# A change to a kernel

A Trainium2 kernel in Tile for eight cores. Each change is traced through the code before it is run; then its result is given, and at the end why.

## The inputs

From the reference program:

~~~python
D_MODEL = 1024
BATCH = 1
SEQ = 256
DEPTH = 2
N_MIXERS = 2
N_POOL_LAYERS = (DEPTH + 1) // 2
N_MOBA_LAYERS = DEPTH // 2
POOL_WINDOWS = (2, 4, 8, 16)
N_POOL_GROUPS = len(POOL_WINDOWS)
POOL_GROUP = D_MODEL // N_POOL_GROUPS
HEAD_DIM = 64
N_HEADS = D_MODEL // HEAD_DIM
MOBA_BLOCK = 256
MOBA_TOPK = 3
Q_CHUNK = 128
NUM_BUCKETS = 32
MAX_DISTANCE = 1024
D_FF = 4 * D_MODEL
EPS = 1e-6
DEPTH_2 = 1
D_CONV = 1024
CONV_K = 31
D_RNN = 1280
LRU_HEADS = 16
LRU_BLOCK = D_RNN // LRU_HEADS
LRU_CONV_K = 4
LRU_C = 8.0
D_FF_2 = ((int(math.ceil(8 * D_MODEL / 3)) + 255) // 256) * 256
IN_SPLITS = (2 * D_CONV, D_RNN, D_RNN, D_MODEL, D_MODEL)
D_IN = sum(IN_SPLITS)
_drawn_inputs = setup_float32
def setup_float32(seed=0):
    out = dict(first_inputs(seed))
    for name, value in second_inputs(seed + 1).items():
        if name != "x":
            out[name + "_2"] = value
    return out
def setup_float32(seed=0):
    import zlib
    import numpy as np
    out = dict(_drawn_inputs(seed))
    spreads = {}
    factors = {'norm_mix': 7.384,
     'norm_mlp': 3.835,
     'pool_scale': 3.608,
     'norm1_g_2': 4.959,
     'b_in_2': 3.388,
     'conv_dw_b_2': 12.495,
     'conv_ln_g_2': 142.965,
     'conv_ln_b_2': 132.477,
     'conv_b_out_2': 92.867,
     'lru_conv_b_2': 12.586,
     'lru_ba_2': 55.546,
     'lru_bx_2': 46.045,
     'norm2_g_2': 17.816,
     'norm_f_g_2': 23.239}
    for name, (base, spread) in spreads.items():
        noise = np.random.default_rng([zlib.crc32(name.encode()), seed]).standard_normal(out[name].shape)
        drawn = base * np.exp(spread * noise) if base else spread * noise
        out[name] = __import__('jax').numpy.asarray(drawn.astype(out[name].dtype))
    for name, factor in factors.items():
        out[name] = (out[name] * factor).astype(out[name].dtype)
    return out
def setup_inputs():
    return {k: jnp.asarray(v).astype(jnp.bfloat16) for k, v in setup_float32(0).items()}
~~~

## The kernel

This version passes the check below. Parts that the changes do not touch are left out, as marked.

~~~python
import math
import numpy as np
import ml_dtypes
import concourse.bass as bass
from concourse import mybir
A = mybir.AluOpType
AF = mybir.ActivationFunctionType
AX = mybir.AxisListType
BF = mybir.dt.bfloat16
F32 = mybir.dt.float32
FH = mybir.dt.float16
G8 = [list(range(8))]
ALL = ("core_a", "core_b", "hbm")
EPS = 1e-6
# ... lines 15 to 73 left out
def kernel(tc, ins, outs):
    nc = tc.nc
    V, S, T, P = nc.vector, nc.scalar, nc.tensor, nc.gpsimd
    out = outs[0]
    from contextlib import ExitStack
    with ExitStack() as es:
        wp = es.enter_context(tc.tile_pool(name="w", bufs=1))
        ap = es.enter_context(tc.tile_pool(name="a", bufs=1))
        psp = es.enter_context(tc.tile_pool(name="ps", bufs=1, space=bass.MemoryType.PSUM))
        es.enter_context(tc.manual_schedule(engines={mybir.EngineType.PE, mybir.EngineType.Activation, mybir.EngineType.SP, mybir.EngineType.DVE, mybir.EngineType.Pool}))
        pid = nc.partition_id()
        def wt(name, shape, dt=BF, tag=None):
            return wp.tile(shape, dt, name=name, tag=tag or name, bufs=1)
        def at(name, shape, dt=BF, tag=None, bufs=1):
            if tag is None:
                return ap.tile(shape, dt, name=name)
            return ap.tile(shape, dt, name=name, tag=tag, bufs=bufs)
        def mmps(name, shape=None, dt=F32):
            return psp.tile(shape or [128, 512], dt, name=name, tag="mm", bufs=4)
        def accps(name, shape=None, dt=F32):
            return psp.tile(shape or [128, 256], dt, name=name, tag="acc", bufs=2)
        def stps(name, shape=None, dt=F32):
            return psp.tile(shape or [128, 256], dt, name=name, tag="st", bufs=2)
        gate = [None]
        def ld(o, i, eng=None):
            if not isinstance(i, bass.AP):
                i = i[:]
            d = (eng or nc.sync).dma_start(out=o, in_=i)
            if eng is None and gate[0] is not None:
                tc.add_manual_dep(d.ins, gate[0].ins.name, mybir.DependencyInfo(mybir.DependencyClass.Sync, mybir.DependencyReason.DATA), reason="load after")
                gate[0] = None
            return d
        cst_d = nc.inline_tensor(_bf(_cst()), name="cst_c")
        oneh_d = nc.inline_tensor(_bf(_onehot()), name="oneh_c")
        seld = nc.inline_tensor(np.tile(np.where(np.arange(16) % 2 == 0, EPS, 1.0).astype(np.float32)[:, None], (1, 128)), name="sel_c")
        stA = at("stA", [32, 128])
        stB = at("stB", [64, 128])
        stC = at("stC", [32, 80])
        where = {}
        fill = {id(stA): 0, id(stB): 0, id(stC): 0}
        def vec(st, name, src, n, eng=None):
            p0 = fill[id(st)]
            where[name] = (st, p0)
            ld(st[p0:p0 + n, :], src, eng)
            fill[id(st)] = p0 + n
# ... lines 119 to 124 left out
        fill[id(st0)] = fill[id(stS)] = fill[id(stL)] = 0
# ... lines 126 to 128 left out
        vec(st0, "c", ins["c"][0].rearrange("(f p) -> f p", p=128), 8)
        ld(x_sb[:], xr[:, :, bass.ds((pid // 2) * 256, 256)], nc.scalar)
        ld(cst[:], cst_d[bass.ds(pid // 2, 1)].rearrange("g p n -> p (g n)"))
        vec(st0, "cown", ins["c"][:, bass.ds(pid * 128, 128)], 1, nc.scalar)
        V.memset(wz[:], 0.0)
        V.memset(stA[:], 0.0)
        V.memset(stB[:], 0.0)
        V.memset(stC[:], 0.0)
        wmA = wt("wmA", [128, 3, 1024], tag="s13")
        ld(wmA[:, 0:2, :], ins["w_mod"][0, bass.ds(pid * 128, 128), 2048:4096].rearrange("p (j n) -> p j n", j=2))
        ld(wmA[:, 2, :], ins["w_mod"][0, bass.ds(pid * 128, 128), 4096:5120])
        dact = at("dact", [1, 1], F32)
        S.activation(out=dact[:], in_=wz[0:1, 0:1], func=AF.Exp)
        wpool = wt("wpool", [128, 2, 128])
        ld(wpool[:], ins["w_pool"][0, 0].rearrange("(k p) n -> p k n", p=128))
        wm0 = ins["w_mod"][0]
        wsc1 = wt("wsc1", [128, 8, 256], tag="s4")
        ld(wsc1[:], wm0.rearrange("(k p) n -> p k n", p=128)[:, :, bass.ds(1024 + (pid // 2) * 256, 256)])
        vec(stS, "bsc1g", ins["b_mod"][0, bass.ds(1024 + (pid // 2) * 256, 256)].rearrange("(f p) -> f p", p=128), 2, nc.scalar)
# ... lines 148 to 159 stand in the diff
        V.memset(ones_b[:], 1.0)
        ones8 = at("ones8", [8, 128], F32)
        V.memset(ones8[:], 1.0)
        epsc = at("epsc", [128, 1], F32)
# ... lines 164 to 166 left out
        GAT = "R p f -> S p R f"
        A2A = "R p S f -> S p R f"
        ROW = "R p f -> S (R p) f"
        class Block:
# ... lines 171 to 175 left out
            def send(self, key, src, kind, pat):
                d, sem = self.dst[key], self.cc.sems[self.at[key]]
                n = self.cc.remote_dma_broadcast_einops(d[:], src[:], remote_sem=sem, **{kind: pat})
                self.cc.wait_inc(sem, n, acquire=[d[:]])
                self.left -= 1
                if self.left == 0:
                    self.cm.__exit__(None, None, None)
        def u_tiles(nm, f16, n=1):
            out = {}
            for h in range(2):
                w = 130 if (h == 0 and f16) else 128
                out[f"U{h}"] = at(f"U{nm}{h}", [128, 8, w], FH if f16 else BF, tag=f"U{h}", bufs=2)
                out[f"R{h}"] = at(f"R{nm}{h}", [8 * n, 128], F32, tag=f"R{n}{h}", bufs=2)
            return out
        def h_tiles(nm, dt=FH, tag="rcv"):
            return {f"{tag}{h}": at(f"{tag}{nm}{h}", [128, 8, 128], dt, tag=f"{tag}{h}") for h in range(2)}
        blk = [None]
        def open_block(**dst):
            blk[0] = Block(**dst)
        open_block(ssq=at("SSQ", [128, 8, 2], F32), modA=at("mrA", [128, 8, 3], F32), **u_tiles("m0", True))
        nw_ = [0]
        def warm(n, w=512):
            if n <= 0:
                return
            nw_[0] += 1
            d = mmps(f"dum{nw_[0]}")
            for _ in range(n):
                T.matmul(d[:, 0:w], wz[:, 0:128], wz[:, 0:w], start=True, stop=True)
        vt_ = {}
        def turn(st, n, w):
            ps = stps(f"vps{len(vt_)}", [w, n], BF)
            T.transpose(ps[:], st[:], ident[0:n, 0:n])
            v = at(f"vecs{len(vt_)}", [w, n], F32)
            V.tensor_copy(out=v[:], in_=ps[:])
            vt_[id(st)] = v
        def vv(name, i=0, n=1):
            st, p0 = where[name]
            return vt_[id(st)][:, p0 + i:p0 + i + n]
        v8 = vv
        def modpart(nm, w, nj):
            ps = stps(f"mp{nm}", [128, 8 * nj])
            for s in range(8):
                for j in range(nj):
                    c = s * nj + j
                    T.matmul(ps[:, c:c + 1], w[:, j, s * 128:(s + 1) * 128], cact[:, 8:9], start=True, stop=True)
            snd = at(f"ms{nm}", [128, 8, nj], F32)
            g = V.tensor_copy(out=snd[:], in_=ps[:].rearrange("p (s j) -> p s j", s=8))
            return (blk[0].dst["mod" + nm[0]], snd), g
        def modsum(nm, rcv, b, nj):
            m = at(f"mo{nm}", [128, nj], F32)
            V.tensor_reduce(out=m[:], in_=rcv[:].rearrange("p r j -> p j r"), op=A.add, axis=AX.X)
            V.tensor_tensor(out=m[:], in0=m[:], in1=b, op=A.add)
            return m
        def scale_of(nm, sc, g):
            m = at(nm, [128, 1], F32)
            V.scalar_tensor_tensor(out=m[:], in0=sc, scalar=1.0, in1=g, op0=A.add, op1=A.mult)
            return m[:]
        wu, wd = [], []
        def load_up(l, c, k):
            if c == 0 and k == 0:
                wu.append(wt(f"wu{l}", [128, 8, 512]))
            cs, ks = slice(c * 256, c * 256 + 256), slice(k * 4, k * 4 + 4)
            return ld(wu[l][:, ks, cs], ins["w_up"][l].rearrange("(k p) n -> p k n", p=128)[:, ks, cs])
        def load_down(l, k, n=2):
            if k == 0:
                wd.append(wt(f"wd{l}", [128, 4, 1024]))
            return ld(wd[l][:, k:k + n, :], ins["w_down"][l].rearrange("(k p) n -> p k n", p=128)[:, k:k + n, :])
        warm(3)
# ... lines 244 to 246 left out
        V.tensor_copy(out=xo[:], in_=x_sb[:, :, bass.ds((pid % 2) * 128, 128)])
        for h in range(2):
            V.scalar_tensor_tensor(out=junk[:, h, :], in0=xo[:, h, :], scalar=1.0, in1=xo[:, h, :], op0=A.mult, op1=A.mult, accum_out=ssq[:, h:h + 1])
        blk[0].send("ssq", ssq, "repeat", GAT)
        P.memset(relb[32:33, :], -1e30)
        vec(stA, "bmod", ins["b_mod"][:].rearrange("l (j d) -> (l j) d", j=6)[:, bass.ds(pid * 128, 128)], 12, nc.gpsimd)
        vec(stA, "pscale", ins["pool_scale"], 1, nc.gpsimd)
        vec(stA, "nmlp", ins["norm_mlp"], 2, nc.gpsimd)
        vec(stA, "nmix", ins["norm_mix"][:, bass.ds(pid * 128, 128)], 2, nc.gpsimd)
        ld(relb[0:32, :], ins["rel_bias"], nc.gpsimd)
        ld(oneh[:], oneh_d[:], nc.gpsimd)
        vec(stL, "lam", ins["lru_lambda_2"][0].rearrange("(h p) -> h p", p=80), 2, nc.gpsimd)
        turn(st0, 9, 128)
        warm(4)
        ce = at("ce", [128, 9], F32)
        S.activation(out=ce[:], in_=vv("c", 0, 9), func=AF.Exp, scale=-1.0)
        V.tensor_scalar(out=ce[:], in0=ce[:], scalar1=1.0, scalar2=None, op0=A.add)
        V.reciprocal(out=ce[:], in_=ce[:])
        cact = at("cact", [128, 9], FH)
        V.tensor_tensor(out=cact[:], in0=ce[:], in1=vv("c", 0, 9), op=A.mult)
        S.activation(out=dact[:], in_=epsc[0:1, :], func=AF.Abs_reciprocal_sqrt)
        r0 = at("r0", [128, 2], F32)
        V.tensor_reduce(out=r0[:], in_=blk[0].dst["ssq"][:].rearrange("p r j -> p j r"), op=A.add, axis=AX.X)
        S.activation(out=r0[:], in_=r0[:], func=AF.Abs_reciprocal_sqrt, scale=1.0 / 1024, bias=epsc[:])
        turn(stS, 4, 128)
        xs = at("xs", [128, 2, 256], FH)
        for h in range(2):
            V.tensor_scalar(out=xs[:, h, :], in0=x_sb[:, h, :], scalar1=r0[:, h:h + 1], scalar2=None, op0=A.mult)
        pl = at("pl", [128, 2, 256], FH)
        plp = [mmps(f"pl{f}", [128, 256]) for f in range(2)]
# ... lines 277 to 279 left out
        V.tensor_copy(out=pl[:, 0, :], in_=plp[0][:])
        S.copy(out=pl[:, 1, :], in_=plp[1][:])
        x0ps = mmps("x0ps", [128, 256], BF)
# ... lines 283 to 285 left out
        S.copy(out=x0[:], in_=x0ps[:])
        load_up(0, 0, 0)
        load_up(0, 0, 1)
        vec(stB, "nfin", ins["norm_final"][:].unsqueeze(0), 1)
# ... lines 290 to 307 stand in the diff
        idh = at("idh", [128, 128], FH)
        V.tensor_copy(out=idh[:], in_=ident[:])
        identf = at("identf", [128, 128], F32)
        V.tensor_copy(out=identf[:], in_=ident[:])
        mps = stps("mps", [128, 2])
        for f in range(2):
            for k in range(8):
                T.matmul(mps[:, f:f + 1], wsc1[:, k, f * 128:(f + 1) * 128], cact[:, k:k + 1], start=(k == 0), stop=(k == 7))
        sc1g = at("sc1g", [128, 2], F32)
# ... lines 317 to 329 stand in the diff
                S.copy(out=eb[:], in_=ps[:])
                ebs.append(eb)
        def toeplitz_out():
            for h in range(2):
                scr = nc.dram_tensor(f"toep{h}", [128 * 513], BF)
                ld(scr[:].rearrange("(p w) -> p w", w=513)[:, 0:384], ebs[h][:])
                scrs.append(scr)
        def toeplitz_in():
            for h in range(2):
                tv = scrs[h][128:128 + 127 * 512 + 512].rearrange("(p w) -> p w", w=512)
# ... lines 340 to 346 stand in the diff
        yps = accps("yps")
        for k in range(2):
            T.matmul(yps[:], wps[:, k, :], pl[:, k, :], start=(k == 0), stop=(k == 1))
        nml64 = at("nml64", [128, 4], F32)
        V.tensor_scalar(out=nml64[:, 0:2], in0=vv("nmlp", 0, 2), scalar1=1.0 / 64, scalar2=None, op0=A.mult)
        V.tensor_scalar(out=nml64[:, 2:3], in0=vv("nmix", 1), scalar1=1.0 / 64, scalar2=None, op0=A.mult)
        class Sender:
            def __init__(self, nm, f16, sh=None, stat=None, n=1):
                self.nm, self.f16, self.sh, self.n = nm, f16, sh, n
                self.stat = ones_b if stat is None else stat
                self.U, self.R, self.u, self.sq = [None] * 2, [None] * 2, [None] * 2, [None] * 2
            def put(self, h, src, scale=None, ufrom=None, kept=None):
                nm = f"{self.nm}{h}"
                w = 130 if (h == 0 and self.f16) else 128
                u = at(f"u{nm}", [128, w], FH if self.f16 else BF, tag=f"u{h}", bufs=2)
# ... lines 362 to 364 left out
                if ufrom is not None:
                    src = ufrom(u, h)
                else:
                    self.du = V.tensor_scalar(out=u[:, 0:128], in0=src, scalar1=scale, scalar2=None, op0=A.mult)
                sq = at(f"sq{nm}", [128, 128], tag=f"sq{h}", bufs=2)
                S.activation(out=sq[:], in_=src, func=AF.Square)
                if kept is not None:
                    kept(h)
                self.u[h], self.sq[h] = u, sq
            def go(self, h, gated=None):
                nm, n = f"{self.nm}{h}", self.n
                ps = stps(f"sps{nm}", [n, 128])
                T.matmul(ps[:], self.stat[:], self.sq[h][:], start=True, stop=True)
                st = at(f"st{nm}", [n, 128], F32, tag=f"strow{n}{h}", bufs=2)
                g = V.tensor_copy(out=st[:], in_=ps[:])
                if gated is not None:
                    gate[0] = g
                    gated()
                blk[0].send(f"U{h}", self.u[h], "repeat", GAT)
                blk[0].send(f"R{h}", st, "repeat", ROW)
                self.U[h], self.R[h] = blk[0].dst[f"U{h}"], blk[0].dst[f"R{h}"]
            def rstat(self, h):
                nm = f"{self.nm}{h}"
                ps = stps(f"rps{nm}", [128, 128])
                T.matmul(ps[:], ones8[:], self.R[h][:], start=True, stop=True)
                r = at(f"r{nm}", [128, 128], F32, tag=f"rr{h}", bufs=2)
                k2 = 4096.0 if self.f16 else 1.0
                S.activation(out=r[:], in_=ps[:], func=AF.Abs_reciprocal_sqrt, scale=1.0 / 1024 / k2, bias=(epsk if self.f16 else epsc)[:])
                return r
        def keep(nm, h, ps):
            xn = at(f"x{nm}{h}", [128, 128], F32, tag=f"xk{h}", bufs=2)
            V.tensor_copy(out=xn[:], in_=ps)
            return xn
        def bc(r, n, p=128):
            return r[0:p, :].unsqueeze(1).to_broadcast([p, n, 128])
# ... lines 400 to 459 stand in the diff
            V.tensor_scalar(out=dg[:], in0=id64[:], scalar1=g[:], scalar2=None, op0=A.mult)
            for h in range(2):
                for k in range(8):
                    T.matmul(acc[h][:], dg[:], rcv[h][:, k, :], start=False, stop=(k == 7))
                yield h, acc[h]
        modA = modsum("A", itA[0], vv("bmod", 2, 3), 3)
        g1p = at("g1p", [128, 1], F32)
        V.tensor_tensor(out=g1p[:], in0=modA[:, 0:1], in1=vv("pscale"), op=A.mult)
        scm0 = scale_of("scm0", modA[:, 2:3], nml64[:, 0:1])
        sd = Sender("m0", True, modA[:, 1:2])
        x1 = []
        for h in range(2):
            xn = at(f"x1{h}", [128, 128], F32, tag=f"xk{h}", bufs=2)
            V.scalar_tensor_tensor(out=xn[:], in0=yps[:, hs(h)], scalar=g1p[:], in1=x0[:, hs(h)], op0=A.mult, op1=A.add)
            x1.append(xn)
            sd.put(h, xn[:], scm0)
            if h == 1:
                gate[0] = sd.du
            else:
                gate[0] = sd.du
# ... lines 480 to 486 stand in the diff
        spm = at("spm", [80, 2], F32)
        wqkv = wt("wqkv", [128, 8, 3, 128])
        wmB = wt("wmB", [128, 5, 1024], tag="s12")
        wmG = wt("wmG", [128, 2, 1024])
# ... lines 491 to 505 stand in the diff
        def partB():
            blk[0].send("modG", modpart("G0", wmG[:, 0:1, :], 1)[0][1], "rearrange", A2A)
            mB["it"], _ = modpart("B", wmB, 2)
# ... lines 509 to 514 stand in the diff
                load_qkv(2)
                toeplitz_in()
        wo = wt("wo", [128, 8, 128])
        def loads2():
            ld(wmB[:, 2:5, :], ins["w_mod"][1, bass.ds(pid * 128, 128), 2048:5120].rearrange("p (j n) -> p j n", j=3))
            ld(wo[:], ins["w_o"][0].rearrange("(k p) n -> p k n", p=128))
            load_up(1, 0, 1)
        vtz = at("vtz", [128, 2, 384], FH)
        qz = [at(f"qz{h}", [128, 2, 128], FH) for h in range(2)]
        def fill0():
            V.memset(vtz[:], 0.0)
            for h in range(2):
                V.memset(qz[h][:], 0.0)
            V.tensor_scalar(out=spa[:], in0=v8("lam", 0, 2), scalar1=-1.0, scalar2=None, op0=A.mult)
            V.tensor_tensor(out=spa[:], in0=spa[:], in1=v8("lam", 0, 2), op=A.max)
        x2 = [None, None]
        for h, ps in mlp("m0", sd, x1, vv("bmod", 5), 0, partB, gated=loads1, after=after0, fill=fill0, late=late0):
            if h == 0:
                modB = modsum("B", mB["it"][0], vv("bmod", 6, 2), 2)
                scat = scale_of("scat", modB[:, 1:2], nml64[:, 2:3])
                sd = Sender("at", True, modB[:, 0:1])
            def kept(h, ps=ps):
                x2[h] = keep("2", h, ps[:])
            sd.put(h, ps[:], scat, kept=kept)
# ... lines 539 to 544 stand in the diff
        def cd_make(eng, k0, k1):
            for k in range(k0, k1):
                eng.tensor_scalar(out=cd[:, k, :], in0=ident[:], scalar1=vv("cdw", k), scalar2=None, op0=A.mult)
        bq = at("bq", [128, 3], F32)
        qk = []
        vps_ = []
        rr = []
        q_, k_, v_ = [], [], []
        sps = []
        pe = [at("peA", [128, 2, 128], FH), at("peB", [128, 2, 256], FH)]
        nmx = [at(f"nmx{h}", [128, 2], F32) for h in range(2)]
        sm = [at(f"sm{h}", [128, 2], F32) for h in range(2)]
        def qkmm(h, mid=None):
            w = 128 if h else 130
            ps = mmps(f"qk{h}", [128, 2, w])
            for t in range(2):
                for k in range(8):
                    T.matmul(ps[:, t, :], wqkv[:, k, t, :], sd.U[h][:, k, :], start=(k == 0), stop=(k == 7))
                if t == 0 and h == 0:
                    sd.go(1, loads2)
                    open_block(**h_tiles("", FH, "O"), modC=at("mrC", [128, 8, 3], F32), **u_tiles("m1", True))
                    cd_make(P, 0, 8)
                if t == 0 and mid is not None:
                    mid()
            return ps
        def qkev(h, ps, r):
            if h == 0:
                V.tensor_scalar(out=bq[:, 0:1], in0=ps[:, 0, 128:129], scalar1=0.125, scalar2=None, op0=A.mult)
            tt = at(f"tq{h}", [128, 128], F32, tag="tv", bufs=2)
            V.tensor_tensor(out=tt[:], in0=ps[:, 0, 0:128], in1=r[:], op=A.mult)
            kk = at(f"k{h}", [128, 128], FH)
            V.tensor_tensor(out=kk[:], in0=ps[:, 1, 0:128], in1=r[:], op=A.mult)
            q = qz[h]
            for e in range(2):
                es_ = slice(e * 64, e * 64 + 64)
                V.tensor_scalar(out=q[es_, e, :], in0=tt[es_, :], scalar1=0.125, scalar2=bq[es_, 0:1], op0=A.mult, op1=A.add)
            q_.append(q)
            k_.append(kk)
        def smm(h):
            tb, n = (TbB, 256) if h else (TbA, 128)
            ps = mmps(f"sp{h}", [128, 2, n])
# ... lines 586 to 590 left out
        def vmm(h):
            w = 128 if h else 130
            ps = mmps(f"v{h}", [128, w])
            for k in range(8):
                T.matmul(ps[:], wqkv[:, k, 2, :], sd.U[h][:, k, :], start=(k == 0), stop=(k == 7))
            return ps
        def vev(h, ps, r):
            if h == 0:
                V.tensor_copy(out=bq[:, 2:3], in_=ps[:, 128:129])
            v = at(f"v{h}", [128, 128], FH)
# ... lines 601 to 606 stand in the diff
            for e in range(2):
                S.activation(out=pe[h][:, e, :], in_=ps[:, e, :], func=AF.Exp, bias=nmx[h][:, e:e + 1], accum_out=sm[h][:, e:e + 1])
        def pnorm(h):
            V.reciprocal(out=sm[h][:], in_=sm[h][:])
            for e in range(2):
                V.tensor_scalar(out=pe[h][:, e, :], in0=pe[h][:, e, :], scalar1=sm[h][:, e:e + 1], scalar2=None, op0=A.mult)
        def ptrans(h):
            n = h + 1
            ps = mmps(f"pt{h}", [128, 2 * n, 128], FH)
            for e in range(2):
                for j in range(n):
                    T.transpose(ps[:, e * n + j, :], pe[h][:, e, hs(j)], idh[:])
            pt = at(f"pt{h}", [128, 2 * n, 128], FH)
            V.tensor_copy(out=pt[:], in_=ps[:])
            return pt
        def av(h, pt):
            n = h + 1
            ps = accps(f"av{h}", [128, 128])
            todo = [(e, j) for e in range(2) for j in range(n)]
            for e, j in todo:
                T.matmul(ps[:], vtz[:, j, e * 128:e * 128 + 128], pt[:, e * n + j, :], start=((e, j) == todo[0]), stop=((e, j) == todo[-1]))
            oT = at(f"oT{h}", [128, 128], FH)
            g = V.tensor_scalar(out=oT[:], in0=ps[:], scalar1=bq[:, 2:3], scalar2=None, op0=A.add)
            return oT, g
        qkA = qkmm(0)
        rA = sd.rstat(0)
        qkev(0, qkA, rA)
        rB_ = []
# ... lines 635 to 683 stand in the diff
            V.tensor_scalar(out=xq[:], in0=x2[h][:], scalar1=scm1, scalar2=None, op0=A.mult)
            x2s.append(xq)
        ld4 = at("ld4", [80, 8, 80])
        hb8 = at("hb8", [80, 4], F32)
        hb = at("hb", [128, 4], F32)
# ... lines 689 to 711 stand in the diff
            ps = accps(f"wops{h}", [128, 128])
            for k in range(8):
                T.matmul(ps[:], wo[:, k, :], O[h][:, k, :], start=(k == 0), stop=(k == 7))
            def u_m1(u, h, ps=ps):
                sd.du = V.scalar_tensor_tensor(out=u[:, 0:128], in0=ps[:], scalar=g1s[:], in1=x2s[h][:], op0=A.mult, op1=A.add)
                xn = at(f"x3{h}", [128, 128], F32, tag=f"xk{h}", bufs=2)
                V.scalar_tensor_tensor(out=xn[:], in0=ps[:], scalar=modC[:, 0:1], in1=x2[h][:], op0=A.mult, op1=A.add)
                x3[h] = xn
                return xn[:]
            sd.put(h, None, ufrom=u_m1)
            gate[0] = sd.du
            if h == 0:
                load_up(1, 1, 1)
                warm(2)
                sd.go(0)
# ... lines 727 to 733 left out
        for nm, base, n in (("ga_", 0, 128), ("gg_", 1024, 128), ("rx", 2048, 160), ("rg", 3328, 160), ("sa", 4608, 128), ("sb", 5632, 128)):
            woff[nm], wbase[nm] = o, (base, n)
            o += n
        def load_in(nm):
            base, n = wbase[nm]
            return ld(win[:, :, woff[nm]:woff[nm] + n], wr[:, :, bass.ds(base + pid * n, n)])
        def loads3():
            load_down(1, 2)
            ld(wmG[:, 1:2, :], ins["w_mod"][1, bass.ds(pid * 128, 128), 5120:6144].unsqueeze(1))
            load_in("ga_")
            load_in("gg_")
        def late1(h, ge):
            if h == 0:
# ... lines 747 to 753 stand in the diff
        w2 = wt("w2", [128, 3, 1024], tag="s6")
        def loads4():
            load_in("rg")
            ld(wlru[:, 0:2, :], ins["lru_wa_2"][0].rearrange("h i j -> i h j"))
            ld(wlru[:, 2:4, :], ins["lru_wx_2"][0].rearrange("h i j -> i h j"))
            load_in("sa")
            load_in("sb")
            ld(wlo[:], ins["lru_w_out_2"][0].rearrange("(k p) n -> p k n", p=80))
            ld(wco[:], ins["conv_w_out_2"][0].rearrange("(k p) n -> p k n", p=128))
        def loads5():
            ld(wmx[:], ins["w_mix_out_2"][0].rearrange("(k p) n -> p k n", p=128))
            for t, nm in enumerate(("ffn_w1_2", "ffn_w3_2")):
                ld(w13[:, :, t, :], ins[nm][0].rearrange("(k p) n -> p k n", p=128))
        def loads6():
            ld(w2[:, 0:2, :], ins["ffn_w2_2"][0, 0:256].rearrange("(k p) n -> p k n", p=128))
            ld(w2[0:96, 2, :], ins["ffn_w2_2"][0, 256:352])
        load_down(1, 0)
        def after1():
            open_block(**h_tiles("m1"), modG=at("mrG1", [128, 8, 1], F32), **u_tiles("b2", False, 2))
        eps2 = at("eps2", [128, 1], F32)
        V.memset(eps2[:], EPS * EPS)
        one = at("one", [128, 1], F32)
# ... lines 776 to 781 left out
        V.tensor_scalar(out=sel1[:], in0=sel4[:], scalar1=0.5, scalar2=None, op0=A.is_lt)
        tiny = at("tiny", [128, 1], F32)
        V.memset(tiny[:], 1e-24)
        upad = at("upad", [128, 30 + 256])
        V.memset(upad[:, 0:30], 0.0)
        rxp = at("rxp", [80, 2, 3 + 256])
# ... lines 788 to 794 stand in the diff
                x4[h] = keep("4", h, ps[:])
            sd.put(h, ps[:], nfn1[:], kept=kept)
            if h == 0:
                warm(2)
                sd.go(0)
        def after2():
            sd.go(1, loads4)
            open_block(LR=at("LR", [8, 512], F32), HG0=at("HG0", [80, 8, 256]), HG1=at("HG1", [80, 8, 256]), **h_tiles("su", BF), **h_tiles("mm", BF, "O"), **u_tiles("ff", False))
        def zmm(nm, h, off, n, mid=None):
            ps = mmps(f"z{nm}{h}", [n, 2, 128])
            for j in range(2):
                for k in range(8):
                    T.matmul(ps[:, j, :], win[:, k, off + j * n:off + j * n + n], sd.U[h][:, k, :], start=(k == 0), stop=(k == 7))
                if mid is not None and j == 0:
# ... lines 809 to 811 left out
        def rtot(h):
            ps = stps(f"pe2{h}", [128, 128])
            T.matmul(ps[:], sel4[:], sd.R[h][:], start=True, stop=True)
            rt[h] = at(f"rt{h}", [128, 128], F32)
            S.activation(out=rt[h][:], in_=ps[:], func=AF.Abs_reciprocal_sqrt, scale=1.0 / 1024, bias=eps2[:])
        def zt(nm, h, ps, n):
            t = at(f"zt{nm}{h}", [n, 2, 128], F32, tag="zt", bufs=6)
            V.tensor_tensor(out=t[:], in0=ps[:], in1=bc(rt[h], 2, n), op=A.mult)
            return t
        def rxev(h, z):
            for e in range(2):
                V.tensor_scalar(out=rxp[:, e, 3 + h * 128:131 + h * 128], in0=z[:, e, :], scalar1=v8("brx", e), scalar2=None, op0=A.add)
        def gated_u(h, z):
            S.activation(out=z[:, 1, :], in_=z[:, 1, :], func=AF.Tanh, scale=0.5, bias=hb[:, 0:1])
            V.scalar_tensor_tensor(out=upad[:, 30 + h * 128:158 + h * 128], in0=z[:, 1, :], scalar=1.0, in1=z[:, 0, :], op0=A.add, op1=A.mult)
        def half_a(z):
            V.tensor_scalar(out=z[:, 0, :], in0=z[:, 0, :], scalar1=0.5, scalar2=hb[:, 3:4], op0=A.mult, op1=A.add)
# ... lines 829 to 837 left out
        S.activation(out=gd[:], in_=epsc[0:1, :], func=AF.Gelu_apprx_tanh)
        prx = zmm("rx", 1, woff["rx"], 80)
        zga.append(zt("ga", 1, pga, 128))
# ... lines 841 to 855 left out
        xps = mmps("xps", [80, 2, 256])
# ... lines 857 to 859 left out
        for e in range(2):
            S.activation(out=xbb[:, e, :], in_=xps[:, e, :], func=AF.Identity, bias=v8("lcb", e))
# ... lines 862 to 865 left out
            V.tensor_scalar(out=xbf[:, e, :], in0=xps[:, e, :], scalar1=v8("lcb", e), scalar2=None, op0=A.add)
# ... lines 867 to 899 left out
        S.activation(out=dact[:], in_=gl[0:1, 1, 255:256], func=AF.Abs_reciprocal_sqrt)
# ... lines 901 to 903 left out
        S.activation(out=sd_[:], in_=tr[:], func=AF.Abs_reciprocal_sqrt, bias=one[0:80, :])
        S.activation(out=sq_[:], in_=tr[:], func=AF.Abs_reciprocal_sqrt, bias=tiny[0:80, :])
# ... lines 906 to 913 left out
        S.activation(out=sd_[:], in_=sd_[:], func=AF.Square)
# ... lines 915 to 922 left out
        S.activation(out=tr[:], in_=sd_[:], func=AF.Identity, scale=2.0, bias=mone[0:80, :])
        V.tensor_tensor(out=sq_[:], in0=sq_[:], in1=ti[:], op=A.mult)
        V.tensor_tensor(out=sq_[:], in0=sq_[:], in1=sd_[:], op=A.mult)
# ... lines 926 to 945 left out
        S.activation(out=gd[:], in_=var[1][0:1, 0:1], func=AF.Silu)
# ... lines 947 to 969 left out
            V.scalar_tensor_tensor(out=xh[:], in0=x4[h][:], scalar=vv("nfin"), in1=r4[h][:], op0=A.mult, op1=A.mult)
# ... lines 971 to 984 left out
            V.scalar_tensor_tensor(out=zs[h][:, 0, :], in0=y[:], scalar=vv("cbo"), in1=zs[h][:, 0, :], op0=A.add, op1=A.mult)
# ... lines 986 to 989 left out
        S.activation(out=dact[:], in_=zs[1][0:1, 0, 0:1], func=AF.Abs_reciprocal_sqrt)
        warm(3)
        sd = Sender("ff", False)
# ... lines 993 to 1038 left out
        S.activation(out=gd[:], in_=r6[0:1, 0:1], func=AF.Silu)
# ... lines 1040 to 1046 left out
        V.tensor_copy(out=nfg[:], in_=nps[:])
        fr, acc = [], []
# ... lines 1049 to 1065 left out
        S.activation(out=dact[:], in_=fs[0:1, 7, 0:1], func=AF.Abs_reciprocal_sqrt)
# ... lines 1067 to 1089 left out
~~~

## The check

Each version is built for the chip and then run in the instruction-level simulator with its race detector on. The run must end, and the outputs must be finite and agree with the reference within bounds. A version can fail by a data race, a semaphore race, a deadlock, NaN or inf, wrong values, a read of memory that it has not written, or a refusal by the build. The simulator fills memory that was never written with NaN and refuses most reads of bytes that still belong to an earlier tile. Tile gives a tile its slot at its first write; tiles of one tag take their slots in the order in which the code first writes them, while other ready work may be reordered; a deadlock over slots is found when the kernel is built.

## Change 1, to the kernel above

~~~diff
--- before.py
+++ after.py
@@ -148,12 +148,6 @@
         vec(stS, "nmixg", ins["norm_mix"][0, bass.ds((pid // 2) * 256, 256)].rearrange("(f p) -> f p", p=128), 2, nc.scalar)
         relb = at("relb", [33, 2])
         oneh = at("oneh", [33, 384])
-        vec(stC, "brx", ins["b_in_2"][0, bass.ds(2048 + pid * 160, 160)].rearrange("(h p) -> h p", p=80), 2, nc.scalar)
-        vec(stC, "brg", ins["b_in_2"][0, bass.ds(3328 + pid * 160, 160)].rearrange("(h p) -> h p", p=80), 2, nc.scalar)
-        vec(stC, "lcw", ins["lru_conv_w_2"][0].rearrange("k (h p) -> (k h) p", p=80), 8, nc.scalar)
-        vec(stC, "lcb", ins["lru_conv_b_2"][0].rearrange("(h p) -> h p", p=80), 2, nc.scalar)
-        vec(stC, "lba", ins["lru_ba_2"][0].rearrange("(h p) -> h p", p=80), 2, nc.scalar)
-        vec(stC, "lbx", ins["lru_bx_2"][0].rearrange("(h p) -> h p", p=80), 2, nc.scalar)
         ident = cst[:, 512:640]
         band = cst[:, 0:512].rearrange("p (k t) -> p k t", k=2)
         ones_b = at("ones_b", [128, 1])
@@ -290,18 +284,14 @@
         vec(stB, "n1g", ins["norm1_g_2"], 1)
         vec(stB, "n2g", ins["norm2_g_2"], 1)
         vec(stB, "cdb", ins["conv_dw_b_2"], 1)
-        vec(stB, "cbo", ins["conv_b_out_2"], 1)
-        vec(stB, "lng", ins["conv_ln_g_2"], 1)
-        vec(stB, "lnb", ins["conv_ln_b_2"], 1)
-        vec(stB, "bin01", ins["b_in_2"][0, 0:2048].rearrange("(j d) -> j d", j=2)[:, bass.ds(pid * 128, 128)], 2)
-        vec(stB, "bin45", ins["b_in_2"][0, 4608:6656].rearrange("(j d) -> j d", j=2)[:, bass.ds(pid * 128, 128)], 2)
-        vec(stB, "cdw", ins["conv_dw_w_2"][0], 31)
         sel4 = at("sel4", [16, 128], F32)
-        ld(sel4[:], seld[:])
         itA, gA = modpart("A", wmA, 3)
         gate[0] = gA
         load_up(0, 1, 0)
         load_up(0, 1, 1)
+        rb8 = at("rb8", [33, 2, 128])
+        for h in range(2):
+            P.tensor_copy(out=rb8[:, h, :], in_=relb[:, h:h + 1].to_broadcast([33, 128]))
         blk[0].send("modA", itA[1], "rearrange", A2A)
         id64 = at("id64", [128, 128], FH)
         V.tensor_scalar(out=id64[:], in0=ident[:], scalar1=64.0, scalar2=None, op0=A.mult)
@@ -317,13 +307,11 @@
         V.tensor_tensor(out=sc1g[:], in0=mps[:, 0:2], in1=vv("bsc1g", 0, 2), op=A.add)
         V.scalar_tensor_tensor(out=sc1g[:], in0=sc1g[:], scalar=1.0, in1=vv("nmixg", 0, 2), op0=A.add, op1=A.mult)
         turn(stA, 32, 128)
-        rb8 = at("rb8", [33, 2, 128])
         TbA = at("TbA", [128, 2, 128])
         TbB = at("TbB", [128, 2, 256])
         ebs, scrs = [], []
         def toeplitz():
             for h in range(2):
-                P.tensor_copy(out=rb8[:, h, :], in_=relb[:, h:h + 1].to_broadcast([33, 128]))
                 ps = stps(f"eps{h}", [128, 384])
                 T.matmul(ps[:], rb8[:, h, :], oneh[:], start=True, stop=True)
                 eb = at(f"eb{h}", [128, 384])
@@ -340,7 +328,6 @@
                 ld(TbA[:, h, :], tv[:, 128:256])
                 ld(TbB[:, h, :], tv[:, 0:256])
         toeplitz()
-        toeplitz_out()
         wps = at("wps", [128, 2, 128], FH)
         for k in range(2):
             V.tensor_scalar(out=wps[:, k, :], in0=wpool[:, k, :], scalar1=sc1g[:, k:k + 1], scalar2=None, op0=A.mult)
@@ -400,60 +387,69 @@
         def mlp(nm, sd, xl, bg, l, extra=None, gated=None, after=None, fill=None, fill2=None, late=None):
             dg = at(f"dg{nm}", [128, 128], FH)
             b_ = [at(f"b{nm}{p}", [128, 2], F32, tag=f"b{p}") for p in range(2)]
-            a2 = []
-            for h in range(2):
+            a2 = [at(f"a2{nm}{h}", [128, 4, 128], FH, tag=f"a2{h}") for h in range(2)]
+            rs, pend = [None, None], []
+            snds = [at(f"snd{nm}{h}", [128, 8, 128], FH, tag=f"snd{h}") for h in range(2)]
+            rcv, acc = [], []
+            def up(h, p):
                 w = 128 if h else 130
-                ah = at(f"a2{nm}{h}", [128, 4, 128], FH, tag=f"a2{h}")
-                a2.append(ah)
-                pend = None
-                r = None
-                for p in range(2):
-                    ps = mmps(f"up{nm}{h}{p}", [128, 2, w])
-                    for j in range(2):
-                        m = 2 * p + j
-                        for k in range(8):
-                            T.matmul(ps[:, j, :], wu[l][:, k, m * 128:(m + 1) * 128], sd.U[h][:, k, :], start=(k == 0), stop=(k == 7))
-                        if h == 0 and m == 0:
-                            sd.go(1, gated)
-                            if after is not None:
-                                after()
-                    if p == 0:
-                        if h == 0 and fill is not None:
-                            fill()
-                        r = sd.rstat(h)
-                    if h == 0:
-                        V.tensor_scalar(out=b_[p][:], in0=ps[:, :, 128], scalar1=0.125, scalar2=None, op0=A.mult)
-                    t = at(f"t{nm}{h}{p}", [128, 2, 128], F32, tag="t", bufs=4)
-                    V.tensor_tensor(out=t[:], in0=ps[:, :, 0:128], in1=bc(r, 2), op=A.mult)
-                    th = at(f"th{nm}{h}{p}", [128, 2, 128], FH, tag="th", bufs=4)
-                    for j in range(2):
-                        S.activation(out=th[:, j, :], in_=t[:, j, :], func=AF.Relu, scale=0.125, bias=b_[p][:, j:j + 1])
-                    if pend is not None:
-                        V.tensor_tensor(out=ah[:, 0:2, :], in0=pend[:], in1=pend[:], op=A.mult)
-                    pend = th
-                V.tensor_tensor(out=ah[:, 2:4, :], in0=pend[:], in1=pend[:], op=A.mult)
-            rcv, acc = [], []
-            for h in range(2):
-                snd = at(f"snd{nm}{h}", [128, 8, 128], FH, tag=f"snd{h}")
-                for q in range(2):
-                    ps = mmps(f"dn{nm}{h}{q}", [128, 4, 128])
-                    for j in range(4):
-                        s = 4 * q + j
-                        for k in range(4):
-                            T.matmul(ps[:, j, :], wd[l][:, k, s * 128:(s + 1) * 128], a2[h][:, k, :], start=(k == 0), stop=(k == 3))
-                    if q == 0:
-                        V.tensor_copy(out=snd[:, 0:4, :], in_=ps[:])
-                    else:
-                        ge = S.copy(out=snd[:, 4:8, :], in_=ps[:])
-                if late is not None:
-                    late(h, ge)
-                blk[0].send(f"rcv{h}", snd, "rearrange", A2A)
+                ps = mmps(f"up{nm}{h}{p}", [128, 2, w])
+                for j in range(2):
+                    m = 2 * p + j
+                    for k in range(8):
+                        T.matmul(ps[:, j, :], wu[l][:, k, m * 128:(m + 1) * 128], sd.U[h][:, k, :], start=(k == 0), stop=(k == 7))
+                    if h == 0 and m == 0:
+                        sd.go(1, gated)
+                        if after is not None:
+                            after()
+                if p == 0:
+                    if h == 0 and fill is not None:
+                        fill()
+                    rs[h] = sd.rstat(h)
                 if h == 0:
-                    extra()
+                    V.tensor_scalar(out=b_[p][:], in0=ps[:, :, 128], scalar1=0.125, scalar2=None, op0=A.mult)
+                t = at(f"t{nm}{h}{p}", [128, 2, 128], F32, tag="t", bufs=4)
+                V.tensor_tensor(out=t[:], in0=ps[:, :, 0:128], in1=bc(rs[h], 2), op=A.mult)
+                th = at(f"th{nm}{h}{p}", [128, 2, 128], FH, tag="th", bufs=4)
+                for j in range(2):
+                    S.activation(out=th[:, j, :], in_=t[:, j, :], func=AF.Relu, scale=0.125, bias=b_[p][:, j:j + 1])
+                pend.append((h, p, th))
+                if len(pend) > 1:
+                    square()
+            def square():
+                h, p, th = pend.pop(0)
+                V.tensor_tensor(out=a2[h][:, 2 * p:2 * p + 2, :], in0=th[:], in1=th[:], op=A.mult)
+            def down(h, q):
+                ps = mmps(f"dn{nm}{h}{q}", [128, 4, 128])
+                for j in range(4):
+                    s = 4 * q + j
+                    for k in range(4):
+                        T.matmul(ps[:, j, :], wd[l][:, k, s * 128:(s + 1) * 128], a2[h][:, k, :], start=(k == 0), stop=(k == 3))
+                if q == 0:
+                    V.tensor_copy(out=snds[h][:, 0:4, :], in_=ps[:])
+                else:
+                    V.tensor_copy(out=snds[h][:, 4:6, :], in_=ps[:, 0:2, :])
+                    ge = S.copy(out=snds[h][:, 6:8, :], in_=ps[:, 2:4, :])
+                    if late is not None:
+                        late(h, ge)
+                    blk[0].send(f"rcv{h}", snds[h], "rearrange", A2A)
+            def first(h):
                 ps = accps(f"sum{nm}{h}", [128, 128])
                 T.matmul(ps[:], identf[:], xl[h][:], start=True, stop=False)
                 rcv.append(blk[0].dst[f"rcv{h}"])
                 acc.append(ps)
+            up(0, 0)
+            up(0, 1)
+            up(1, 0)
+            down(0, 0)
+            down(0, 1)
+            extra()
+            first(0)
+            up(1, 1)
+            square()
+            down(1, 0)
+            down(1, 1)
+            first(1)
             if fill2 is not None:
                 fill2()
             g = modsum(f"G{nm}", blk[0].dst["modG"], bg, 1)
@@ -480,7 +476,7 @@
                 load_down(0, 0, 1)
                 warm(3)
                 sd.go(0)
-                warm(2)
+                warm(3)
         sp_ = at("sp_", [80, 2], F32)
         spa = at("spa", [80, 2], F32)
         spu = at("spu", [80, 2], F32)
@@ -491,15 +487,27 @@
         def load_qkv(t):
             return ld(wqkv[:, :, t, :], ins["w_qkv"][0].rearrange("(k p) n -> p k n", p=128)[:, :, bass.ds(t * 1024 + pid * 128, 128)])
         load_down(0, 1, 2)
+        toeplitz_out()
         turn(stL, 2, 80)
-        turn(stB, 64, 128)
-        turn(stC, 32, 80)
         def loads1():
             load_down(0, 3, 1)
             ld(wmB[:, 0:2, :], ins["w_mod"][1, bass.ds(pid * 128, 128), 0:2048].rearrange("p (j n) -> p j n", j=2))
             ld(wmG[:, 0:1, :], ins["w_mod"][0, bass.ds(pid * 128, 128), 5120:6144].unsqueeze(1))
             load_qkv(0)
             load_qkv(1)
+            vec(stB, "cbo", ins["conv_b_out_2"], 1)
+            vec(stB, "lng", ins["conv_ln_g_2"], 1)
+            vec(stB, "lnb", ins["conv_ln_b_2"], 1)
+            vec(stB, "bin01", ins["b_in_2"][0, 0:2048].rearrange("(j d) -> j d", j=2)[:, bass.ds(pid * 128, 128)], 2)
+            vec(stB, "bin45", ins["b_in_2"][0, 4608:6656].rearrange("(j d) -> j d", j=2)[:, bass.ds(pid * 128, 128)], 2)
+            vec(stB, "cdw", ins["conv_dw_w_2"][0], 31)
+            vec(stC, "brx", ins["b_in_2"][0, bass.ds(2048 + pid * 160, 160)].rearrange("(h p) -> h p", p=80), 2)
+            vec(stC, "brg", ins["b_in_2"][0, bass.ds(3328 + pid * 160, 160)].rearrange("(h p) -> h p", p=80), 2)
+            vec(stC, "lcw", ins["lru_conv_w_2"][0].rearrange("k (h p) -> (k h) p", p=80), 8)
+            vec(stC, "lcb", ins["lru_conv_b_2"][0].rearrange("(h p) -> h p", p=80), 2)
+            vec(stC, "lba", ins["lru_ba_2"][0].rearrange("(h p) -> h p", p=80), 2)
+            vec(stC, "lbx", ins["lru_bx_2"][0].rearrange("(h p) -> h p", p=80), 2)
+            ld(sel4[:], seld[:])
         def after0():
             open_block(**h_tiles("m0"), modB=at("mrB", [128, 8, 2], F32), modG=at("mrG0", [128, 8, 1], F32), **u_tiles("at", True))
         mB = {}
@@ -509,6 +517,23 @@
             blk[0].send("modB", mB["it"][1], "rearrange", A2A)
         def partG():
             blk[0].send("modG", modpart("G1", wmG[:, 1:2, :], 1)[0][1], "rearrange", A2A)
+            P.tensor_scalar(out=spu[:], in0=spu[:], scalar1=-1.0, scalar2=None, op0=A.add)
+            P.tensor_tensor(out=nf2[:, 1:2], in0=vv("nfin"), in1=vv("nfin"), op=A.mult)
+            P.tensor_scalar(out=spm[:], in0=spu[:], scalar1=0.0, scalar2=None, op0=A.is_equal)
+            P.tensor_tensor(out=nfn1[:], in0=vv("nfin"), in1=vv("n1g"), op=A.mult)
+            P.tensor_tensor(out=spu[:], in0=spu[:], in1=spm[:], op=A.add)
+            P.tensor_scalar(out=hb[:, 0:1], in0=vv("bin01", 1), scalar1=0.5, scalar2=None, op0=A.mult)
+            P.tensor_scalar(out=spu[:], in0=spu[:], scalar1=-1.0, scalar2=None, op0=A.pow)
+            P.tensor_scalar(out=hb[:, 1:3], in0=vv("bin45", 0, 2), scalar1=0.5, scalar2=None, op0=A.mult)
+            P.tensor_tensor(out=sp_[:], in0=sp_[:], in1=spu[:], op=A.mult)
+            P.tensor_scalar(out=hb[:, 3:4], in0=vv("bin01", 0), scalar1=0.5, scalar2=None, op0=A.mult)
+            P.tensor_tensor(out=sp_[:], in0=sp_[:], in1=spm[:], op=A.add)
+            P.tensor_scalar(out=spm[:], in0=v8("lam", 0, 2), scalar1=-1.0, scalar2=0.0, op0=A.mult, op1=A.max)
+            P.tensor_tensor(out=sp_[:], in0=sp_[:], in1=spa[:], op=A.mult)
+            P.tensor_scalar(out=hb8[:, 0:2], in0=v8("lba", 0, 2), scalar1=0.5, scalar2=None, op0=A.mult)
+            P.tensor_tensor(out=sp_[:], in0=sp_[:], in1=spm[:], op=A.add)
+            P.tensor_scalar(out=hb8[:, 2:4], in0=v8("lbx", 0, 2), scalar1=0.5, scalar2=None, op0=A.mult)
+            P.tensor_scalar(out=sp_[:], in0=sp_[:], scalar1=2.0, scalar2=None, op0=A.mult)
         def late0(h, ge):
             if h == 0:
                 gate[0] = ge
@@ -539,6 +564,8 @@
             if h == 0:
                 gate[0] = sd.du
                 load_up(1, 0, 0)
+                turn(stB, 64, 128)
+                turn(stC, 32, 80)
                 warm(2)
                 sd.go(0)
         cd = wt("cd", [128, 31, 128], tag="wd0")
@@ -601,6 +628,9 @@
             V.tensor_tensor(out=v[:], in0=ps[:, 0:128], in1=r[:], op=A.mult)
             v_.append(v)
         def smax(h, ps):
+            if h == 0:
+                V.tensor_reduce(out=nmx[h][:], in_=ps[:], op=A.max, axis=AX.X, negate=True)
+                return
             for e in range(2):
                 V.tensor_reduce(out=nmx[h][:, e:e + 1], in_=ps[:, e, :], op=A.max, axis=AX.X, negate=True)
         def sexp(h, ps):
@@ -635,49 +665,54 @@
         def mid():
             rB_.append(sd.rstat(1))
             S.activation(out=dact[:], in_=rB_[0][0:1, 0:1], func=AF.Exp)
+        vtps = [None, None]
+        def vturn(h):
+            vtps[h] = stps(f"vtps{h}", [128, 128], FH)
+            T.transpose(vtps[h][:], v_[h][:], idh[:])
+        def vput(h):
+            V.tensor_copy(out=vtz[:, h, :].rearrange("p (e c) -> p e c", c=192)[:, :, 0:64], in_=vtps[h][:].rearrange("p (e c) -> p e c", c=64))
         vA = vmm(0)
         qkB = qkmm(1, mid)
         rB = rB_[0]
+        vev(0, vA, rA)
         spA = smm(0)
         smax(0, spA)
         qkev(1, qkB, rB)
         sexp(0, spA)
-        warm(2)
-        vev(0, vA, rA)
+        vturn(0)
+        warm(1)
         spB = smm(1)
+        vput(0)
+        pnorm(0)
         vB = vmm(1)
-        itC, gC = modpart("C", wmB[:, 2:5, :], 3)
-        blk[0].send("modC", itC[1], "rearrange", A2A)
-        pnorm(0)
+        ptA = ptrans(0)
         smax(1, spB)
         sexp(1, spB)
+        itC, gC = modpart("C", wmB[:, 2:5, :], 3)
+        oA, goA = av(0, ptA)
         vev(1, vB, rB)
-        vtps = stps("vtps", [128, 2, 128], FH)
-        for h in range(2):
-            T.transpose(vtps[:, h, :], v_[h][:], idh[:])
-        warm(2)
-        ptA = ptrans(0)
-        for h in range(2):
-            V.tensor_copy(out=vtz[:, h, :].rearrange("p (e c) -> p e c", c=192)[:, :, 0:64], in_=vtps[:, h, :].rearrange("p (e c) -> p e c", c=64))
-        warm(1)
-        oA, goA = av(0, ptA)
+        vturn(1)
         blk[0].send("O0", oA, "repeat", GAT)
+        blk[0].send("modC", itC[1], "rearrange", A2A)
         gate[0] = goA
         load_up(1, 1, 0)
+        vput(1)
         pnorm(1)
+        warm(1)
+        ptB = ptrans(1)
+        warm(1)
+        oB, goB = av(1, ptB)
+        blk[0].send("O1", oB, "repeat", GAT)
         S.activation(out=spa[:], in_=spa[:], func=AF.Exp, scale=-1.0)
         V.tensor_scalar(out=spu[:], in0=spa[:], scalar1=1.0, scalar2=None, op0=A.add)
         S.activation(out=sp_[:], in_=spu[:], func=AF.Ln)
         S.activation(out=dact[:], in_=epsc[0:1, :], func=AF.Abs_reciprocal_sqrt)
-        ptB = ptrans(1)
-        oB, goB = av(1, ptB)
-        blk[0].send("O1", oB, "repeat", GAT)
         modC = modsum("C", itC[0], vv("bmod", 8, 3), 3)
         scm1 = scale_of("scm1", modC[:, 2:3], nml64[:, 1:2])
         g1s = at("g1s", [128, 1], F32)
         V.tensor_tensor(out=g1s[:], in0=modC[:, 0:1], in1=scm1, op=A.mult)
         O = [blk[0].dst["O0"], blk[0].dst["O1"]]
-        cd_make(P, 8, 15)
+        cd_make(P, 8, 13)
         x2s = []
         for h in range(2):
             xq = at(f"x2s{h}", [128, 128], F32)
@@ -689,23 +724,6 @@
         nf2 = at("nf2", [128, 2])
         nfn1 = at("nfn1", [128, 1], F32)
         V.memset(nf2[:, 0:1], 1.0)
-        V.tensor_scalar(out=spu[:], in0=spu[:], scalar1=-1.0, scalar2=None, op0=A.add)
-        V.tensor_tensor(out=nf2[:, 1:2], in0=vv("nfin"), in1=vv("nfin"), op=A.mult)
-        V.tensor_scalar(out=spm[:], in0=spu[:], scalar1=0.0, scalar2=None, op0=A.is_equal)
-        V.tensor_tensor(out=nfn1[:], in0=vv("nfin"), in1=vv("n1g"), op=A.mult)
-        V.tensor_tensor(out=spu[:], in0=spu[:], in1=spm[:], op=A.add)
-        V.tensor_scalar(out=hb[:, 0:1], in0=vv("bin01", 1), scalar1=0.5, scalar2=None, op0=A.mult)
-        V.reciprocal(out=spu[:], in_=spu[:])
-        V.tensor_scalar(out=hb[:, 1:3], in0=vv("bin45", 0, 2), scalar1=0.5, scalar2=None, op0=A.mult)
-        V.tensor_tensor(out=sp_[:], in0=sp_[:], in1=spu[:], op=A.mult)
-        V.tensor_scalar(out=hb[:, 3:4], in0=vv("bin01", 0), scalar1=0.5, scalar2=None, op0=A.mult)
-        V.tensor_tensor(out=sp_[:], in0=sp_[:], in1=spm[:], op=A.add)
-        V.tensor_scalar(out=spm[:], in0=v8("lam", 0, 2), scalar1=-1.0, scalar2=0.0, op0=A.mult, op1=A.max)
-        V.tensor_tensor(out=sp_[:], in0=sp_[:], in1=spa[:], op=A.mult)
-        V.tensor_scalar(out=hb8[:, 0:2], in0=v8("lba", 0, 2), scalar1=0.5, scalar2=None, op0=A.mult)
-        V.tensor_tensor(out=sp_[:], in0=sp_[:], in1=spm[:], op=A.add)
-        V.tensor_scalar(out=hb8[:, 2:4], in0=v8("lbx", 0, 2), scalar1=0.5, scalar2=None, op0=A.mult)
-        V.tensor_scalar(out=sp_[:], in0=sp_[:], scalar1=2.0, scalar2=None, op0=A.mult)
         sd = Sender("m1", True, modC[:, 1:2])
         x3 = [None, None]
         for h in range(2):
@@ -747,7 +765,8 @@
                 gate[0] = ge
                 load_in("rx")
         def prep1():
-            cd_make(P, 15, 31)
+            cd_make(P, 13, 31)
+        def fill2_1():
             for k in range(8):
                 P.tensor_scalar(out=ld4[:, k, :], in0=ident[0:80, 0:80], scalar1=v8("lcw", k), scalar2=None, op0=A.mult)
         w13 = wt("w13", [128, 8, 2, 352], tag="s12")
@@ -788,7 +807,7 @@
         V.memset(rxp[:, :, 0:3], 0.0)
         x4 = [None, None]
         sd = (sd,)
-        for h, ps in mlp("m1", sd[0], x3, vv("bmod", 11), 1, partG, gated=loads3, after=after1, fill=prep1, late=late1):
+        for h, ps in mlp("m1", sd[0], x3, vv("bmod", 11), 1, partG, gated=loads3, after=after1, fill=prep1, fill2=fill2_1, late=late1):
             if h == 0:
                 sd = Sender("b2", False, stat=nf2, n=2)
             def kept(h, ps=ps):
~~~

### Trace

1. The diff, hunk by hunk.
- Six `vec(stC, ...)` loads leave the scalar queue; the six later `stB` loads and `ld(sel4[:], seld[:])` leave the early part. All reappear in `loads1` on the sync queue.
- The `rb8` copies on Pool move ahead of the `modA` send; `toeplitz_out()` moves past `load_down(0, 1, 2)`.
- `mlp` is rebuilt as `up`, `square`, `down`, `first`; tags `mm`, `acc`, `st`, `a2*`, `snd*`, `t`, `th`. The second half of a `dn` bank is read by DVE and ACT.
- One `warm` grows by 1. `turn(stB)` and `turn(stC)` move into the first `x2` trip.
- A 17-instruction chain goes from DVE to Pool inside `partG`; the reciprocal becomes `A.pow` with -1.
- `smax(0)` becomes one reduce. `vtps` becomes two `st` tiles; attention is reordered; `O0` is sent before `modC`.
- `cd_make` splits at 13; `ld4` moves to `fill2_1`.

2. Do moved vectors keep their rows and have bytes before a read? `vec` takes rows from `fill`. `stB` is filled nfin, n1g, n2g, cdb, then cbo, lng, lnb, bin01, bin45, cdw, the old order: rows 0-3, 4-6, 7-8, 9-10, 11-41. `stC` gives 2+2+8+2+2+2 = 18 of 32 rows. The memsets of both precede every load. `loads1` runs inside `sd.go(1, gated)` of `up(0, 0)`; the turns come later, after `mlp` yields. The first printed reader of `stB` is `cd_make(P, 0, 8)` in `qkmm(0)`, after `turn(stB, 64, 128)`. `vt_` therefore has the key. `sel4` is loaded there too, and `sel1` reads it much later.

3. Can the sync queue wait on itself? `loads1` is gated by the statistics copy `g`, which needs only `sps`. `toeplitz_out` needs `ebs`, made by `toeplitz()` earlier. `toeplitz_in` is reached from `late0`, after `toeplitz_out` has appended both entries of `scrs`, so the Python index and the DRAM order both hold. Nothing in `loads1` needs the turns; no cycle appears.

4. `rb8`: `P.memset(relb[32:33, :], -1e30)` and the gpsimd load of rows 0-31 are both written before the new copies. Pool touches SBUF only, and each output partition comes from the same input partition. `toeplitz` still reads `rb8[:, h, :]` under the same name.

5. `mlp` by hand.
- `up(0,0)`: pend has 1. `up(0,1)`: pend has 2, so `square` writes `a2[0][:, 0:2]`. `up(1,0)`: `square` writes `a2[0][:, 2:4]`.
- `down(0,0)` and `down(0,1)` now have all four k. `up(1,1)` squares (1,0), the bare `square()` does (1,1), and `down(1,*)` follows.
- `rs[1]` is set in `up(1,0)` and used in `up(1,1)`; `b_[1]` is set in `up(0,1)`. `th` holds at most 2 live of 4.

6. PSUM slots there. `mm` order is up00, up01, up10, dn00, dn01, up11, dn10, dn11. dn01 needs up00 released, whose DVE reads precede. up11 needs up01's, also earlier on DVE. dn10 needs up10's, dn11 needs dn00's. In `acc`, `first(0)` opens sum0 and `first(1)` sum1; the earlier `yps` or `wops` readers precede both. A group left open across `up(1,1)` is harmless, since other tiles lie in other banks. In `st` every rps and mp tile is read by the next ACT or DVE step.

7. Does the split evacuation collide? `V.tensor_copy(out=snds[h][:, 4:6, :], in_=ps[:, 0:2, :])` and `S.copy(out=snds[h][:, 6:8, :], in_=ps[:, 2:4, :])` read one bank on all quadrants. The Trainium skill's PSUM page counts two reads by different engines as a collision, even at disjoint columns. Tile orders any same-bank pair of two engines within a tensor, so ACT follows DVE. The send reads all of `snds[h]` and waits for both.

8. Blocks and remote sends. In `up(0,0)`, `sd.go(1, gated)` makes the last U1 and R1 sends of the old block, then `after()` opens the next. `rcv0`, `modG`, `modB`, `rcv1` land in the new one. `rstat(1)` moves ahead of the `rcv0` send, but depends only on R1, which every core sent before. No core withholds what another needs. O0 before modC keeps per-key semaphores in `self.at[key]` and the same count in `left`; part of the body of `Block` is left out.

9. Attention, PE order: v0, qk1, sp0, vturn0, dum, sp1, v1, pt0, mpC, av0, vturn1, dum, pt1, dum, av1.
- DVE order: vev0, smax0, qkev1, vput0, pnorm0, pt0 copy, smax1, gC, oA, vev1, vput1, pnorm1, pt1 copy, oB.
- `mm`: dum takes qk0's slot (freed by qkev0), sp1 takes v0's (vev0), v1 and pt0 find qk1's (qkev1) and the dum's free, sp0's (sexp0) is free for the next dum, and pt1 comes after sexp1 frees sp1's.
- sexp0 needs smax0; pnorm0 needs sexp0; pt0 needs pnorm0; smax1 comes after the pt0 copy and needs sp1, issued before pt0. No backward edge.

10. `st` in the same stretch: rps1, vtps0, mpC, vtps1. mpC waits for the ACT read of rps1, vtps1 for `vput(0)`; both precede. `vput(0)` writes columns 0-63 and 192-255 of `vtz[:, 0]`; `av(0)` reads j = 0 only, after it. `vput(1)` precedes `av(1)`. Zeros come from `fill0`. `vev(0)` writes `bq[:, 2:3]` before `oA` reads it.

11. `smax(0)`: `sp0` is [128, 2, 128], X reduces the last dim and the output is `nmx[0][:]`, [128, 2]. Both columns are the negated maxima as before; `sexp` reads them per e.

12. The Pool chain.
- Names: `hb`, `hb8`, `nf2`, `nfn1`, `spm` all exist before the m1 `mlp` call. `spu`, `spa`, `sp_` are written by ACT and DVE after `av(1)`.
- Order: spu = u-1, the zero mask, add mask, power -1, times ln(u), plus mask, then `spm` is rewritten after its last read, times `spa`, plus relu(-lam), doubled. This matches the removed lines; the base is positive, with 1 where u-1 was 0, so no inf arises.
- Every operand is SBUF with equal partitions, so no Q7 core reads another's. Whether Pool takes `A.pow` the Trainium skill does not say.

13. Consumers of that chain. `sd.put(h, ps[:], nfn1[:], ...)` and the b2 statistics with `stat=nf2` follow the `extra()` call of `partG` in the code, so Tile orders them. Lines 776 to 781, before that call, are left out; no printed line there reads `sp_`, `hb` or `hb8`. Printed readers, such as `gated_u`, come afterwards.

14. `cd_make` covers 0-8, 8-13 and 13-31 without a gap. `cd` has 31·128 = 3968 elements in the `wd0` slot of 4096; `wd0` is last read by the first `down(1,1)`, before `qkmm(0)` writes `cd`. `fill2_1` writes all eight `ld4` blocks on the second `mlp`, before `xps` at line 856.

15. Weighing: no fault follows from the printed lines. The riskiest new access is the pair of readers on one `dn` bank, closed by Tile's ordering of same-bank engine pairs. The slot chain in attention comes second and closes by the orders in step 9. What remains is the Pool power instruction and the unseen lines. The forecast is a pass.

Verdict before the run: it passes the check (chance of passing: 84 in 100).

### Result

The version was refused by the build.

~~~text
AssertionError: tensor_scalar on nc.gpsimd: op0=pow and op1=bypass must each be one of bypass, add, subtract, mult, max, min, is_equal, is_gt, is_ge, is_le, is_lt, the Pool engine's TENSOR_SCALAR op set (neuron-cc: NCC_IXCG966 "Instruction engine check failed (Pool)"; a bit-vector op pair is a Vector-engine-only form there, NCC_IBIR766). not_equal and the bit-vector ops run on nc.vector.tensor_scalar; divide, pow, mod and abs_max on neither engine's tensor_scalar
~~~

## Trying a fix

The message names a `tensor_scalar` on `nc.gpsimd` with op0=pow and op1=bypass, and lists the operations that Pool's form accepts; pow is not among them. Step 12 left exactly this point open. Of the chain that the change moved into `partG`, only `P.tensor_scalar(out=spu[:], in0=spu[:], scalar1=-1.0, scalar2=None, op0=A.pow)` fits. It replaced `V.reciprocal(out=spu[:], in_=spu[:])`. The other `P.tensor_scalar` lines there use add, mult, is_equal and max, and `cd_make` and `ld4` use mult, all listed. The message puts pow on neither engine's `tensor_scalar`, so changing only the engine letter would be refused too. A repair has to supply 1/`spu` between the mask add and the product with `sp_`. Restoring the Vector reciprocal at that place does so and leaves the other sixteen instructions on Pool.

~~~diff
--- before.py
+++ after.py
@@ -524,5 +524,5 @@
             P.tensor_tensor(out=spu[:], in0=spu[:], in1=spm[:], op=A.add)
             P.tensor_scalar(out=hb[:, 0:1], in0=vv("bin01", 1), scalar1=0.5, scalar2=None, op0=A.mult)
-            P.tensor_scalar(out=spu[:], in0=spu[:], scalar1=-1.0, scalar2=None, op0=A.pow)
+            V.reciprocal(out=spu[:], in_=spu[:])
             P.tensor_scalar(out=hb[:, 1:3], in0=vv("bin45", 0, 2), scalar1=0.5, scalar2=None, op0=A.mult)
             P.tensor_tensor(out=sp_[:], in0=sp_[:], in1=spu[:], op=A.mult)
~~~

The reciprocal is the removed line's own instruction, and its input is still u-1 with 1 where that was 0, so no division by zero arises. The new risk is one Pool to Vector to Pool hand-over; Tile orders it through `spu`, and the earlier Pool work needs no Vector instruction written after the reciprocal, so no cycle forms. Since the build stopped here, a race or slot fault elsewhere in the large change may still be hidden. A pass is likely. Chance of passing: 83 in 100.

The patched version passed the check.

The pass confirms that `A.pow` was the only thing refused and that the new hand-over closes no cycle; the patched version was not run on a chip. The patch cures the fault: `spu` receives the same reciprocal. In DVE's fixed order the reciprocal precedes the evacuations of `up(1, 1)`, and it waits for Pool's mask add, which follows `cd_make(P, 13, 31)` in Pool's order.

## Why change 1 failed

The deciding rule is the builder's: both ops of a Pool `tensor_scalar` must come from its listed set. It is read from the message. Before the change these lines were safe because the inverse was a `V.reciprocal`, an instruction of its own with no ALU op to be checked. Nothing about ordering or slots enters.

On a chip. The build refuses this version, so no program exists and nothing reaches a chip.

The trace in hindsight. Step 12 reached the right instruction and left open "Whether Pool takes `A.pow`". It had checked that the operands lie in SBUF, that partitions match and that the base is positive, then let the missing rule stand as if it were harmless. Step 15 repeated the item among what remains and still forecast a pass.

The printed code gave warning. The removed line was a different instruction, so the move was also a substitution. `A.pow` appears in none of the printed lines of the passing kernel, and that kernel's printed Pool `tensor_scalar` calls, in `cd_make` and `prep1`, use `A.mult`. An op with no precedent, on a new engine, deserved most of the doubt. The exact op set had to come from knowledge of the builder.

On recount, the slot orders of steps 6 and 10, the rows of step 2 and the sizes of step 14 hold, and the patched version passed with those parts unchanged. Two smaller statements are wrong without bearing on the result. Step 8 says that `rstat(1)` moves ahead of the `rcv0` send, but the old `mlp` already ran it there, in its first loop over `h`; what moved is that send, now ahead of `up(1, 1)`. Step 1 says that the second half of a `dn` bank is read by DVE and ACT; it is the second `dn` tile, `q == 1`, whose first half DVE reads and whose second half ACT reads, as step 7 quotes.

To carry over. When a chain moves from the Vector engine to Pool, check both ops of each `tensor_scalar` in it, rewritten on the way or not, against Pool's permitted set, and treat an op with no precedent in the kernel as an open risk, not as closed.
